# A change to a kernel

A Trainium2 kernel in Tile. Each change is traced through the code before it is run; then its result is given, and at the end why.

## The inputs

From the reference program:

~~~python
D_MODEL = 1024
BATCH = 1
SEQ = 1024
DEPTH = 1
PLE_DIM = 256
BRANCH_WIDTH = D_MODEL // 2
N_BRANCH = 3
FOX_HEAD_DIM = 64
FOX_HEADS = BRANCH_WIDTH // FOX_HEAD_DIM
FOX_WIDTH = FOX_HEADS * FOX_HEAD_DIM
FOX_BLOCK = 128
SC_WIDTH = BRANCH_WIDTH
SC_KERNEL = 3
DN_HEAD_DIM = 128
DN_HEADS = BRANCH_WIDTH // DN_HEAD_DIM
DN_WIDTH = DN_HEADS * DN_HEAD_DIM
DN_CONV = 4
DN_CHUNK = 64
D_FF = 128 * ((8 * D_MODEL // 3 + 127) // 128)
FFN_CONV = 3
EPS = 1e-6
IN_SIZES = (3 * FOX_WIDTH, FOX_HEADS, 3 * SC_WIDTH, 3 * DN_WIDTH, DN_HEADS, DN_HEADS, DN_WIDTH, N_BRANCH * D_MODEL)
IN_WIDTH = sum(IN_SIZES)
kernel_name = 'hybrid_fox_shortconv_gdn_parallel_block'
~~~

The reference program's inputs, by name, type and shape:

~~~text
x: float32 [1, 1024, 1024]
p: float32 [1, 1, 1024, 256]
g_mix: float32 [1, 1024]
w_in: float32 [1, 1024, 8208]
b_fox_f: float32 [1, 8]
fox_q_gain: float32 [1, 64]
fox_k_gain: float32 [1, 64]
sc_conv_w: float32 [1, 3, 512]
dn_conv_w: float32 [1, 4, 1536]
dn_a_log: float32 [1, 4]
dn_dt_bias: float32 [1, 4]
dn_norm_gain: float32 [1, 128]
w_branch: float32 [1, 3, 512, 1024]
w_o: float32 [1, 1024, 1024]
g_ffn: float32 [1, 1024]
w_up: float32 [1, 1024, 5632]
ffn_conv_w: float32 [1, 3, 5632]
w_down: float32 [1, 2816, 1024]
g_ple: float32 [1, 1024]
w_ple_gate: float32 [1, 1024, 1024]
w_ple: float32 [1, 256, 1024]
~~~

## The kernel

This version passes the check below. Parts that the changes do not touch are left out, as marked.

~~~python
from contextlib import ExitStack, contextmanager, nullcontext
import concourse.bass as bass
import concourse.tile as tile
from concourse import mybir
from concourse._compat import with_exitstack
F32 = mybir.dt.float32
F32R = mybir.dt.float32r
AF = mybir.ActivationFunctionType
ALU = mybir.AluOpType
AX = mybir.AxisListType
P = 128
T = 1024
D = 1024
KT = D // P
NF = 22
EPS = 1e-6
BIG = 1e30
LOG2E = 1.4426950408889634
LN2_HI, LN2_LO = 0.693145751953125, 1.4286068203094172e-6
ROUND = 1.5 * 2**23
KEPT = (2, 3)
GROUPS = [KEPT, (0, 1, 4, 5), (6, 8, 10, 7, 9, 11), (12, 13, 14, 15), (16, 18, 20, 17, 19, 21)]
TC_ARGS = dict(schedule_with_timeline_sim=True)
LAG, NDVE, WPOOL = 5, 1, 1
WR, WO, SUMS, SUBS = 2, 5, "gvgv", "vvvvvvg"
PLAIN = 2
MM, PQ, SM1, SM2 = 2, 2, 2, 4
PLAN = {"start": "krr", "tail": "rr", "ahead": "r", "recursion": "rrrrrrrr", "solve": "rrrr",
# ... lines 29 to 37 left out
NB = (slice(0, 512), slice(512, 1024))
C_G1, C_G2, C_G3, C_QG, C_KG, C_SC, C_DN, C_NG, C_FF = 0, 8, 16, 24, 25, 26, 38, 86, 87
NCOL = C_FF + 132
U_FQ, U_FK, U_FV, U_SB, U_SC, U_SV, U_DN, U_Z, U_GT = 0, 4, 8, 12, 16, 20, 24, 36, 40
@with_exitstack
def hybrid_block(ctx: ExitStack, tc: tile.TileContext, I, out, dbg=None):
    nc = tc.nc
    dbg = dbg or {}
    V, S, G, Q = nc.vector, nc.scalar, nc.gpsimd, nc.sync
    uid = [0]
    def nm(s):
        uid[0] += 1
        return f"{s}_{uid[0]}"
    cp = ctx.enter_context(tc.tile_pool(name="cp", bufs=1))
    wp = ctx.enter_context(tc.tile_pool(name="wp", bufs=2))
    xp = ctx.enter_context(tc.tile_pool(name="xp", bufs=16))
    dr = ctx.enter_context(tc.tile_pool(name="dr", bufs=1, space=bass.MemoryType.DRAM))
    scopes, homes = [], {}
    @contextmanager
    def phase(name, psum=None, **roles):
        with ExitStack() as es:
            def pool(n, **k):
                return es.enter_context(tc.tile_pool(name=n, bufs=1, reuse_waits="tile", **k))
            sb = pool(name)
            ps = pool(name + "p", space=bass.MemoryType.PSUM) if psum else None
            old = dict(homes)
            homes.update({r: (sb, n) for r, n in roles.items()})
            homes.update({r: (ps, n) for r, n in (psum or {}).items()})
            scopes.append(sb)
            yield
            scopes.pop()
            homes.clear()
            homes.update(old)
    def pt(tag, bufs, w=512, dt=F32):
        pool, n = homes.setdefault(tag, (scopes[-1], bufs))
        return pool.tile([P, w], dt, tag=tag, name=nm(tag), bufs=n)
    def bank(role):
        pool, n = homes[role]
        return pool.tile([P, 512], F32, tag=role, name=nm(role), bufs=n)
    def mmb():
        return bank("mm")
    def smb():
        return bank("sm")
    def evb():
        return bank("ev")
    def tmp(role="tmp", dt=F32, w=512):
        return pt(role if role in homes else "tmp", 0, 516, dt)[:, 0:w]
    def small(n):
        return cp.tile([P, 8], F32, tag="small", name=nm("small"), bufs=24)[:, 0:n]
    def const(shape, dt, name):
        return cp.tile(shape, dt, tag=name, name=name)
    S.preload_act_table_set("natural_log_exp_and_others")
    cst = const([P, 7, P], F32, "cst")
    cols = const([P, NCOL], F32, "cols")
    rows = const([P, 16], F32, "rows")
    S.dma_start(cols, I["cols"])
    ident, Uf, maskI, maskS, caus, bdf, off32 = (cst[:, i, :] for i in range(7))
    ones_r = const([P, P], F32R, "ones_r")
    def col(i):
        return cols[:, i : i + 1]
    pe = [None]
    def mm(o, l, r, start, stop, more=False):
        pe[0] = nc.tensor.matmul(o, lhsT=l, rhs=r, start=start, stop=stop, skip_group_check=more)
    def split(h, l, x, eng=None):
        S.activation(h, x, AF.Copy)
        (eng or V).tensor_tensor(out=l, in0=x, in1=h.bitcast(F32), op=ALU.subtract)
    weng = [G if WPOOL else V]
    def wraw(src, n=1024):
        wr = wp.tile([P, 1024], F32, tag="wr", name=nm("wr"), bufs=WR)
        Q.dma_start(wr[:, :n], src)
        return wr
    def wsplit(x, eng):
        m = x.shape[-1]
        w = wp.tile([P, 1024], F32R, tag="wo", name=nm("wo"), bufs=WO)
        h, l = w[:, 0:m], w[:, 512 : 512 + m]
        split(h, l, x, eng)
        return h, l
    def wload(src, n=1024, eng=None):
        wr = wraw(src, n)
        return [wsplit(wr[:, c : min(c + 512, n)], eng or weng[0]) for c in range(0, n, 512)]
    def step(ps, w, j, x, nb, first, last):
        h, l = x
        wh, wl = w[j // 4]
        sl = slice(j % 4 * P, j % 4 * P + P)
        mm(ps, wh[:, sl], h[:, NB[nb]], first, False)
        mm(ps, wh[:, sl], l[:, NB[nb]], False, False)
        mm(ps, wl[:, sl], h[:, NB[nb]], False, last)
    def dense(w, kts, mov, evac, koff=0):
        for nb in range(2):
            ps = mmb()
            for j in range(kts):
                step(ps, w, koff + j, mov[j], nb, j == 0, j == kts - 1)
            evac(nb, ps)
    def product(ps, w, xs, more=False):
        wh, wl = w
        for j, x in enumerate(xs):
            sl = slice(j * P, j * P + P)
            h, l = x[:, 0:512], x[:, 512:1024]
            mm(ps, wh[:, sl], h, j == 0 and not more, False, more)
            mm(ps, wh[:, sl], l, False, False, more)
            mm(ps, wl[:, sl], h, False, j == len(xs) - 1, more)
    def operand(x, new):
        o = new()
        split(o[:, 0:512], o[:, 512:1024], x)
        return o
    def moving_sums(b1, b2, new, eng):
        x11, x12, x21, x22 = b1[:, NB[0]], b1[:, NB[1]], b2[:, NB[0]], b2[:, NB[1]]
        t3, t2, t4 = (pt("u", 4) for _ in range(3))
        for e, o, x, y in zip(eng, (t3, x12, t2, t4), (x22, x12, x22, x21), (x12, x11, x12, t2)):
            (G if e == "g" else V).tensor_tensor(out=o, in0=x, in1=y, op=ALU.subtract)
        return {6: operand(t2, new), 5: operand(x12, new), 7: operand(t3, new), 4: operand(t4, new)}
    def wpair(src):
        w = pt("wq", 3, 1024)
        return w, Q.dma_start(w, src).ins
    def stationary(a, b, m):
        a11, a12, a21, a22 = a[:, 0:m], a[:, m : 2 * m], b[:, 0:m], b[:, m : 2 * m]
        s1, s2, s3, s4 = (pt("ws", 3)[:, 0:m] for _ in range(4))
        for e, o, x, y, op in zip(SUMS, (s1, s2, s3, s4), (a21, s1, a11, a12), (a22, a11, a21, s2), (ALU.add,) + (ALU.subtract,) * 3):
            (G if e == "g" else V).tensor_tensor(out=o, in0=x, in1=y, op=op)
        return {k: lambda x=x, e=e: wsplit(x, G if e == "g" else V)
                for k, x, e in zip((1, 4, 2, 6, 3, 7, 5), (a11, a22, a12, s2, s4, s3, s1), SUBS)}
    def seven(pairs, xs):
        old = None
        for new in [*pairs, None]:
            if new:
                w, ev, done = new()
                a, b, c = mmb(), mmb(), mmb()
                s1, u2, v = pt("u", 4), pt("u", 4), pt("u", 4)
                product(a, w[1](), xs[1])
                S.activation(s1, a, AF.Copy)
            if old:
                oa, ob, ou2, ow, oev, odone = old
                product(oa, ow[3](), xs[3], True)
                oev(0, 1, oa)
            if new:
                product(c, w[2](), xs[2])
                ev(0, 0, c, s1)
            if old:
                product(ob, ow[4](), xs[4], True)
                oev(1, 0, ob, ou2)
                odone()
            if new:
                product(a, w[6](), xs[6], True)
                S.activation(u2, a, AF.Copy)
                product(b, w[7](), xs[7])
                product(a, w[5](), xs[5], True)
                S.activation(v, a, AF.Copy)
                ev(1, 1, b, v)
                old = a, b, u2, w, ev, done
    def plain(ws, xs, outs):
        ps = [mmb() for _ in range(4)]
        for k in range(8):
            kt, half = k // 2, k % 2
            for m in range(2):
                wh, wl = ws[2 * m + half]
                sl = slice(kt * P, kt * P + P)
                for nb in range(2):
                    x = xs[half, nb][kt]
                    h, l, o = x[:, 0:512], x[:, 512:1024], ps[2 * m + nb]
                    mm(o, wh[:, sl], h, k == 0, False)
                    mm(o, wh[:, sl], l, False, False)
                    mm(o, wl[:, sl], h, False, k == 7)
        for o, p in zip(outs, ps):
            S.activation(o, p, AF.Copy)
    def rsqrt(ps, scale, neg=False, t=None):
        w = ps.shape[-1]
        y = tmp("y") if w == 512 else small(w)
        if t is None:
            t = tmp("t") if w == 512 else small(w)
        S.activation(t, ps, AF.Ln, scale=scale)
        S.activation(y, t, AF.Exp, scale=-0.5)
        S.activation(t, y, AF.Square)
        V.scalar_tensor_tensor(out=t, in0=t, scalar=(0.5 if neg else -0.5) * scale, in1=ps, op0=ALU.mult, op1=ALU.mult)
        return t, y
    def newton(o, t, y, neg=False):
        V.scalar_tensor_tensor(out=o, in0=t, scalar=-1.5 if neg else 1.5, in1=y, op0=ALU.add, op1=ALU.mult)
    def norm_operand(kt, x, c):
        h, l = (xp.tile([P, T], F32R, tag="xg", name=nm("xg")) for _ in range(2))
        for nb in range(2):
            S.activation(h[:, NB[nb]], x[:, NB[nb]], AF.Copy, scale=col(c + kt))
            V.scalar_tensor_tensor(out=l[:, NB[nb]], in0=x[:, NB[nb]], scalar=col(c + kt),
                                   in1=h.bitcast(F32)[:, NB[nb]], op0=ALU.mult, op1=ALU.subtract)
        return h, l
    def sumsq(acc, x, first, eng=(G, G)):
        for nb in range(2):
            sq = acc[nb] if first else tmp("sq")
            last = S.activation(sq, x[:, NB[nb]], AF.Square).ins
            if not first:
                eng[nb].tensor_tensor(out=acc[nb], in0=acc[nb], in1=sq, op=ALU.add)
        return last
    def make_rstd(acc, between=None):
        r = cp.tile([P, T], F32, tag="rs", name=nm("rs"))
        parts = []
        for nb in range(2):
            h, l = tmp("h", F32R), tmp("l", F32R)
            S.activation(h, acc[nb], AF.Copy)
            V.scalar_tensor_tensor(out=l, in0=acc[nb], scalar=D * EPS / P, in1=h.bitcast(F32),
                                   op0=ALU.add, op1=ALU.subtract)
            parts.append((h, l))
        after = between() if between else None
        for nb in range(2):
            h, l = parts[nb]
            ps = smb()
            with tc.issue_after(after) if after else nullcontext():
                mm(ps, ones_r, h, True, False)
                mm(ps, ones_r, l, False, True)
            newton(r[:, NB[nb]], *rsqrt(ps, 1.0 / D))
        return r
    ydr = [[dr.tile([P, T], F32, tag=f"y{b}{j}", name=f"y{b}{j}") for j in range(4)] for b in range(3)]
    ydn = dr.tile([P, 4, T], F32, tag="ydn", name="ydn")
    qdr = dr.tile([P, 4, T], F32, tag="qdr", name="qdr")
    kdr = dr.tile([P, 4, T], F32, tag="kdr", name="kdr")
    cdr = dr.tile([12, T], F32, tag="cdr", name="cdr")
    vdr = dr.tile([P, 4, T], F32, tag="vdr", name="vdr")
    x2dr, pdr = ([dr.tile([P, T], F32, tag=f"{n}{k}", name=f"{n}{k}") for k in range(8)] for n in ("x2d", "pd"))
    adr = [dr.tile([P, T], F32, tag=f"ad{f}", name=f"ad{f}") for f in range(NF)]
# ... lines 254 to 261 left out
    def first_norm():
# ... lines 263 to 269 left out
        V.tensor_tensor(out=pair[:, :, 1], in0=wsr.rearrange("p (k c) -> p k c", c=16),
                        in1=pair[:, :, 0].bitcast(F32), op=ALU.subtract)
        acc = [pt("acc", 2) for _ in range(2)]
        xr = [pt("xr", 8, T) for _ in range(KT)]
        few, pq, pr_ = ([bank(r) for _ in range(2)] for r in ("sm", "mm", "sm"))
        for kt in range(KT):
# ... lines 276 to 278 left out
            if kt == 0:
                wq = wload(I["win"][U_FQ], eng=V)
            if kt == 2:
                wr, _, _, evac = raw_tile(spare["r"].pop(0), V)
            if kt:
                sumsq(acc, xr[kt - 1], kt == 1, (V, V))
        sumsq(acc, xr[KT - 1], False, (V, V))
        for kt in range(KT):
            for nb in range(2):
# ... lines 288 to 294 left out
        for nb in range(2):
# ... lines 296 to 300 left out
        early[U_FQ] = pq
        rs = make_rstd(acc)
        w, _, _, evac = raw_tile(spare["r"].pop(0))
        for nb in range(2):
# ... lines 305 to 312 left out
        V.tensor_scalar(out=x, in0=x, scalar1=87.0, scalar2=-87.0, op0=ALU.min, op1=ALU.max)
        V.tensor_scalar(out=n, in0=x, scalar1=LOG2E, scalar2=ROUND, op0=ALU.mult, op1=ALU.add)
        V.tensor_scalar(out=n, in0=n, scalar1=-ROUND, scalar2=None, op0=ALU.add)
        V.tensor_scalar(out=k, in0=n, scalar1=127.0, scalar2=None, op0=ALU.add)
        V.tensor_scalar(out=k, in0=k, scalar1=23, scalar2=None, op0=ALU.logical_shift_left)
        V.scalar_tensor_tensor(out=r, in0=n, scalar=-LN2_HI, in1=x, op0=ALU.mult, op1=ALU.add)
        V.scalar_tensor_tensor(out=r, in0=n, scalar=-LN2_LO, in1=r, op0=ALU.mult, op1=ALU.add)
        V.tensor_scalar(out=x, in0=r, scalar1=1.0 / 5040, scalar2=None, op0=ALU.mult)
        for c in (720, 120, 24, 6, 2, 1):
            V.scalar_tensor_tensor(out=x, in0=x, scalar=1.0 / c, in1=r, op0=ALU.add, op1=ALU.mult)
        V.scalar_tensor_tensor(out=x, in0=x, scalar=1.0, in1=k.bitcast(F32), op0=ALU.add, op1=ALU.mult)
    def few_logits(few):
        sm32 = pt("sm32", 1, T)
        for nb, ps in enumerate(few):
            V.tensor_tensor(out=sm32[:32, NB[nb]], in0=ps[:32], in1=rs[:32, NB[nb]], op=ALU.mult)
        pst = smb()
        for t in range(8):
            nc.tensor.transpose(pst[:, t * 32 : t * 32 + 32], sm32[:32, t * P : t * P + P], ident[:32, :32])
        smt = pt("smt", 1, P).rearrange("p (t c) -> p t c", c=16)
        both = pst[:, 0:256].rearrange("p (t k c) -> p t k c", k=2, c=16)
        V.tensor_copy(smt, both[:, :, 0])
        V.tensor_tensor(out=smt, in0=smt, in1=both[:, :, 1], op=ALU.add)
        return smt
    def scalars(smt):
        def flat(tag):
            return pt(tag, 1, 100)
        def byc(t):
            return t[:, 0:96].rearrange("p (c t) -> p c t", t=8)
        def byt(t):
            return t[:, 0:96].rearrange("p (t c) -> p t c", c=12)
        y, ye = flat("Y"), flat("ye")
        Y, Ye = byt(y), byt(ye)
        V.scalar_tensor_tensor(out=Y[:, :, 0:8], in0=smt[:, :, 0:8], scalar=-1.0,
                               in1=rows[:, 0:8].unsqueeze(1).to_broadcast([P, 8, 8]),
                               op0=ALU.mult, op1=ALU.subtract)
        V.tensor_tensor(out=Y[:, :, 8:12], in0=smt[:, :, 12:16],
                        in1=rows[:, 8:12].unsqueeze(1).to_broadcast([P, 8, 4]), op=ALU.add)
        V.scalar_tensor_tensor(out=Ye, in0=Y, scalar=-1.0, in1=Y, op0=ALU.mult, op1=ALU.min)
# ... lines 351 to 354 left out
        V.tensor_scalar(out=z, in0=e, scalar1=2.0, scalar2=None, op0=ALU.add)
        V.reciprocal(z, z)
        V.scalar_tensor_tensor(out=z, in0=z, scalar=2.0, in1=e, op0=ALU.mult, op1=ALU.mult)
        V.scalar_tensor_tensor(out=q, in0=z, scalar=0.25, in1=z, op0=ALU.mult, op1=ALU.mult)
        V.tensor_scalar(out=a, in0=q, scalar1=1.0 / 17, scalar2=None, op0=ALU.mult)
        for c in (15, 13, 11, 9, 7, 5, 3):
            V.scalar_tensor_tensor(out=a, in0=a, scalar=1.0 / c, in1=q, op0=ALU.add, op1=ALU.mult)
        V.scalar_tensor_tensor(out=a, in0=a, scalar=1.0, in1=z, op0=ALU.add, op1=ALU.mult)
        V.scalar_tensor_tensor(out=y[:, 0:96], in0=y[:, 0:96], scalar=0.0, in1=a, op0=ALU.max, op1=ALU.add)
        lf = flat("er")
        V.tensor_scalar(out=byc(lf)[:, 0:8, :], in0=Y[:, :, 0:8].rearrange("p t c -> p c t"), scalar1=-1.0,
                        scalar2=None, op0=ALU.mult)
        V.scalar_tensor_tensor(out=byc(lf)[:, 8:12, :], in0=Y[:, :, 8:12].rearrange("p t c -> p c t"), scalar=-1.0,
                               in1=ye[:, 96:100].unsqueeze(2).to_broadcast([P, 4, 8]), op0=ALU.mult, op1=ALU.mult)
        lfh, lfl = (pt(n, 1, 96, F32R) for n in ("lfh", "lfl"))
        split(lfh, lfl, lf[:, 0:96])
        V.tensor_scalar(out=beta, in0=smt[:, :, 8:12].rearrange("p t c -> p c t"), scalar1=-80.0, scalar2=None,
                        op0=ALU.max)
        S.activation(beta, beta, AF.Exp, scale=-1.0)
        S.activation(beta, beta, AF.Ln, bias=1.0)
        S.activation(beta, beta, AF.Exp, scale=-1.0)
# ... lines 376 to 384 left out
        V.tensor_tensor(out=gall, in0=pg[:, 0:96].rearrange("p (c t) -> p c t", t=8), in1=cpre, op=ALU.add)
# ... lines 386 to 391 left out
        S.activation(eGt, tot[:, 8:12, :], AF.Exp)
        V.tensor_tensor(out=kdx, in0=tot[:, 8:12, :], in1=Gc, op=ALU.subtract)
        S.activation(kdx, kdx, AF.Exp)
        V.scalar_tensor_tensor(out=nbe, in0=eG, scalar=-1.0, in1=beta, op0=ALU.mult, op1=ALU.mult)
    def sq_sum(x, m, eps, q):
        h, l = tmp("h", F32R), tmp("l", F32R)
        S.activation(h, x, AF.Square)
        G.tensor_tensor(out=q, in0=x, in1=x, op=ALU.mult)
        V.scalar_tensor_tensor(out=l, in0=q, scalar=eps, in1=h.bitcast(F32), op0=ALU.add, op1=ALU.subtract)
        ps = evb()
        mm(ps, m, h, True, False)
        mm(ps, m, l, False, True)
        return ps
    def conv_in(nb, prev, k):
        cv = tmp("cv", w=516)
        if nb == 0:
            G.memset(cv[:, 0 : k - 1], 0.0)
        else:
            G.tensor_copy(cv[:, 0 : k - 1], prev[:, 512 : 512 + k - 1])
        return cv
    def conv_out(cv, c0, k):
        o = tmp("o")
        S.activation(o, cv[:, 0:512], AF.Copy, scale=col(c0))
        for i in range(1, k):
            V.scalar_tensor_tensor(out=o, in0=cv[:, i : i + 512], scalar=col(c0 + i), in1=o,
                                   op0=ALU.mult, op1=ALU.add)
        return o
    raw = {}
    def raw_tile(u, eng=None):
        raw[u] = dr.tile([P, T], F32, tag=f"r{u}", name=f"r{u}")
        def f(nb, ps):
            o = tmp("o")
            S.activation(o, ps, AF.Copy)
            Q.dma_start(raw[u][:, NB[nb]], o)
        return wload(I["win"][u], eng=eng), KT, xg, f
    def fox_proj(j):
        def st():
            return pt("st", 10, T, F32R)
        qs, kh, kl, vs = [], [], [], []
        def evac_qk(isq):
            def f(nb, ps):
# ... lines 433 to 440 left out
                def low(o, i, hi):
                    V.scalar_tensor_tensor(out=o, in0=u[i], scalar=g[i], in1=hi.bitcast(F32)[i, s],
                                           op0=ALU.mult, op1=ALU.subtract)
                for e in range(2):
                    a, b = slice(64 * e, 64 * e + 64), slice(64 - 64 * e, 128 - 64 * e)
# ... lines 446 to 454 left out
        def evac_v(nb, ps):
            u = tmp("o")
            V.tensor_tensor(out=u, in0=ps, in1=rs[:, NB[nb]], op=ALU.mult)
            pv = evb()
            for t in range(4):
                nc.tensor.transpose(pv[:, t * P : t * P + P], u[:, t * P : t * P + P], ident)
            p4 = pv.rearrange("p (t h c) -> p t h c", h=2, c=64)
            v4 = vs[nb].rearrange("p t (b c) -> p t b c", c=64)
            S.activation(v4[:, :, 0:4:3, :], p4, AF.Copy)
            V.tensor_tensor(out=v4[:, :, 1:3, :], in0=p4, in1=v4.bitcast(F32)[:, :, 0:4:3, :], op=ALU.subtract)
        def run(kind):
            for o in {"q": (qs,), "k": (kh, kl), "v": (vs,)}[kind]:
                o.extend(st() for _ in range(2))
            if kind == "v":
                vs[:] = [v.rearrange("p (t c) -> p t c", c=256) for v in vs]
            u, f = {"q": (U_FQ, evac_qk(True)), "k": (U_FK, evac_qk(False)), "v": (U_FV, evac_v)}[kind]
            if u + j in early:
                for nb, ps in enumerate(early.pop(u + j)):
                    f(nb, ps)
            else:
                dense(wload(I["win"][u + j]), KT, xg, f)
        return run, (qs, kh, kl, vs)
    def attention_head(j, e):
        hd = 2 * j + e
        cb = pt("cb", 2, T)
        Q.dma_start(cb, cdr[hd].partition_broadcast(P))
        cd = [pt("cd", 2) for _ in range(2)]
        for nb in range(2):
            G.tensor_tensor(out=cd[nb].rearrange("p (t i) -> p t i", i=P), in0=cb[:, NB[nb]].rearrange("p (t i) -> p t i", i=P),
                            in1=caus.unsqueeze(1).to_broadcast([P, 4, P]), op=ALU.add)
        return cb, cd
# ... lines 486 to 525 left out
        py = bank("py")
        def values(i, w, h, l):
            last = i == b
            lv = [vs[(2 * i + k) // 4][:, (2 * i + k) % 4, e * P : e * P + P] for k in range(2)]
            m1 = slice(256, w)
            o1 = py[:, 128:256] if last else py[:, 0:256]
            mm(py[:, 0:256], lv[0], h[:, 0:256], i == 0, False)
            mm(o1, lv[1], h[:, m1], False, False)
            mm(o1, lv[1], l[:, m1], False, False)
            mm(py[:, 0:256], lv[0], l[:, 0:256], False, last)
# ... lines 536 to 551 left out
        V.tensor_tensor(out=yt[a, 0:256], in0=py[a, 0:256], in1=yt[a, 256:512], op=ALU.add)
        Q.dma_start(ydr[0][j][a, 256 * b : 256 * b + 256], yt[a, 0:256])
    eb = [P, 4, P]
    def chunk(t):
        return t.rearrange("p (h i) -> p h i", i=P)
    def hs(h):
        return slice(h * P, h * P + P)
    def dump():
        return pt("dump", 1, P)
    def bc(t, c):
        return t[:, :, c].unsqueeze(2).to_broadcast(eb)
    def cbc(m):
        return m.unsqueeze(1).to_broadcast(eb)
    gdr = {}
    def sigmoid(o):
        sg = tmp("sg")
        V.tensor_scalar(out=sg, in0=o, scalar1=-80.0, scalar2=None, op0=ALU.max)
        S.activation(sg, sg, AF.Exp, scale=-1.0)
        S.activation(sg, sg, AF.Ln, bias=1.0)
        S.activation(sg, sg, AF.Exp, scale=-1.0)
        return sg
    def silu(o):
        sg = sigmoid(o)
        G.tensor_tensor(out=o, in0=o, in1=sg, op=ALU.mult)
        return sg
# ... lines 577 to 579 left out
        def f(nb, ps):
            cv = conv_in(nb, hold.get(0), 4)
            hold[nb] = cv
            V.tensor_tensor(out=cv[:, 3:515], in0=ps, in1=rs[:, NB[nb]], op=ALU.mult)
            o = conv_out(cv, C_DN + 16 * ki + 4 * h, 4)
            sg = silu(o)
            if kind == "k":
                t, y = rsqrt(sq_sum(o, ones_r, EPS / P, sg), 1.0, t=sg)
                G.tensor_tensor(out=o, in0=o, in1=y, op=ALU.mult)
                newton(o, t, o)
            Q.dma_start({"q": qdr, "k": kdr, "v": vdr}[kind][:, h, NB[nb]], o)
        dense(wload(I["win"][U_DN + 4 * ki + h]), KT, xg, f)
    def decay(c, mask, op, sign):
        gb, e = pt("gb", 3), pt("et", 2)
        Q.dma_start(chunk(gb), cdr[8:12, hs(c)].partition_broadcast(P))
        for h in range(4):
            V.scalar_tensor_tensor(out=e[:, hs(h)], in0=gb[:, hs(h)], scalar=Gc[:, h, c : c + 1], in1=mask,
                                   op0=ALU.subtract, op1=op)
        S.activation(e, e, AF.Exp, scale=sign)
        return gb, e
    def dn_solve():
        A, TT = (pt(n, 1, 4096).rearrange("p (x j) -> p x j", j=P) for n in ("A", "TT"))
# ... lines 602 to 613 left out
        LA, TL = pt("LA", 1, 1024), pt("TL", 1, 1024)
# ... lines 615 to 620 left out
        TL = TL.rearrange("p (r c) -> p r c", c=32)
# ... lines 622 to 630 left out
        Ac, Tc = ([x[:, 4 * c : 4 * c + 4, :] for c in range(8)] for x in (A, TT))
        Xs, ws, w2s = [], {}, {}
        def to64(c):
            Xt = pt("X", 8)
# ... lines 635 to 642 left out
            for h in range(4):
                mm(pw[:, hs(h)], A1[:, hs(h)], Xt[:, hs(h)], True, True)
            ws[c] = pt("sw", 2)
            S.activation(ws[c], pw, AF.Copy)
        def add64(c):
            px, pt_ = smb(), smb()
            for h in range(4):
                mm(px[:, hs(h)], Tc[c][:, h, :], ws[c][:, hs(h)], True, True)
            for h in range(4):
                mm(pt_[0:64, h * 64 : h * 64 + 64], ws[c][0:64, h * P : h * P + 64], Tc[c][0:64, h, 0:64], True, True)
            V.tensor_tensor(out=Xs[c], in0=Xs[c], in1=px, op=ALU.subtract)
            t = Tc[c][0:64, :, 0:64]
            V.tensor_tensor(out=t, in0=t, in1=pt_[0:64, 0:256].rearrange("p (h i) -> p h i", i=64), op=ALU.subtract)
        def to128(c):
            p2 = smb()
            for h in range(4):
                mm(p2[0:64, h * 64 : h * 64 + 64], Ac[c][64:128, h, 0:64], chunk(Xs[c])[64:128, h, 64:128], True, True)
            w2s[c] = pt("w2", 2, 256)
            S.activation(w2s[c][0:64], p2[0:64, 0:256], AF.Copy)
        def add128(c):
            p3 = smb()
            for h in range(4):
                f = slice(h * 64, h * 64 + 64)
                mm(p3[0:64, f], Tc[c][0:64, h, 0:64], w2s[c][0:64, f], True, True)
            S.activation(chunk(Xs[c])[0:64, :, 64:128], p3[0:64, 0:256].rearrange("p (h c) -> p h c", c=64),
                         AF.Copy, scale=-1.0)
# ... lines 669 to 681 left out
        V.tensor_tensor(out=chunk(kdt), in0=chunk(pk_), in1=bc(kdx, c), op=ALU.mult)
# ... lines 683 to 685 left out
        V.tensor_tensor(out=chunk(bv), in0=chunk(pv_), in1=bc(beta, c), op=ALU.mult)
# ... lines 687 to 696 left out
        G.tensor_tensor(out=qe, in0=qe, in1=qc, op=ALU.mult)
# ... lines 698 to 700 left out
        V.tensor_tensor(out=pd, in0=ps, in1=et, op=ALU.mult)
# ... lines 702 to 730 left out
    def dn_out(c, Sst, vn, pd, qe):
        po = bank("po")
        for h in range(4):
            if c:
                mm(po[:, hs(h)], qe[:, hs(h)], Sst[:, hs(h)], True, False)
            mm(po[:, hs(h)], pd[:, hs(h)], vn[:, hs(h)], c == 0, True)
        so, s2, ro = small(4), small(4), small(4)
        for h in range(4):
            S.activation(dump(), po[:, hs(h)], AF.Square, accum_out=so[:, h : h + 1])
        V.tensor_scalar(out=s2, in0=ssq_q[:, :, c], scalar1=EPS, scalar2=P * EPS, op0=ALU.add, op1=ALU.mult)
        V.scalar_tensor_tensor(out=so, in0=so, scalar=1.0 / P, in1=s2, op0=ALU.mult, op1=ALU.add)
        newton(ro, *rsqrt(so, 1.0))
        o = pt("on", 1)
        V.tensor_tensor(out=chunk(o), in0=chunk(po), in1=ro.unsqueeze(2).to_broadcast(eb), op=ALU.mult)
        def turn():
            pot = bank("po")
            for h in range(4):
                nc.tensor.transpose(pot[:, hs(h)], o[:, hs(h)], ident)
            yo = pt("yo", 2)
            S.activation(yo, pot, AF.Copy, scale=col(C_NG))
            Q.dma_start(ydn[:, :, hs(c)], chunk(yo))
        return turn
    spare.update({kd: [lambda kd=kd, h=h: dn_tile(kd, h) for h in range(4)] for kd in "kvq"})
    marks = []
    def mark():
        marks.append(pe[0].ins)
    def filler(kinds, back=LAG):
        for k in kinds:
            if spare.get(k):
                with tc.issue_after(marks[max(0, len(marks) - 1 - back)]):
                    f = spare[k].pop(0)
                    f() if k != "r" else dense(*raw_tile(f))
    with phase("fx", psum=dict(mm=MM, ev=1), cv=3, o=4, sg=2, h=1, l=1, y=1,
               smt=1, Y=1, ye=1, en=1, er=1, Yz=1, Yq=1, lfh=1, lfl=1):
        with phase("f0", psum=dict(sm=5), tmp=8):
            rs, few = first_norm()
            smt = few_logits(few)
        with phase("f1", psum=dict(sm=SM1, py=1, pq=PQ)):
            proj = [fox_proj(0)]
            for k in "qk":
# ... lines 771 to 792 left out
            filler(PLAN["tail"])
        with phase("f2", psum=dict(sm=SM2, po=1), X=8, et=2):
            mark()
            filler(PLAN["ahead"], 0)
            with phase("f2s"):
                Xs = dn_solve()
                mark()
                filler(PLAN["solve"], 1)
            with phase("f2t"):
                preps = [dn_prep(0), dn_prep(1)]
                Ss, vns = [None], []
# ... lines 804 to 810 left out
                        turn = dn_out(c - 1, Ss[c - 1], vns[c - 1], *preps[c - 1][3:])
                    if c < 8:
                        if c:
                            turn()
                        if 2 <= c + 1 < 8:
                            preps.append(dn_prep(c + 1))
                        filler(PLAN["steps"][c], 1)
                filler("r" * len(spare["r"]), 0)
                with tc.issue_after(pe[0].ins):
                    turn()
    weng[0] = V
    def xgt():
        return xp.tile([P, T], F32R, tag="xg", name=nm("xg"))
    def big(dt=F32):
        return pt("a", 16, T, dt)
    with phase("la", psum=dict(mm=6, sm=2), a=16, wq=3):
        with phase("me", tmp=9, sg=4, yr=4):
            def yr(w=T):
                return pt("yr", 4, T + 4)[:, 0:w]
            def mul(o, x, y):
                V.tensor_tensor(out=o, in0=x, in1=y, op=ALU.mult)
            def load(d):
                t = yr()
                Q.dma_start(t, d)
                return t
            def short_conv(j):
                c, v, cv = load(raw[U_SC + j]), load(raw[U_SV + j]), yr(T + 2)
                V.memset(cv[:, 0:2], 0.0)
                t = cv[:, 2 : T + 2]
                mul(t, c, v)
                mul(t, t, rs)
                mul(t, t, rs)
                S.activation(c, cv[:, 0:T], AF.Copy, scale=col(C_SC + 3 * j))
                for i in (1, 2):
                    V.scalar_tensor_tensor(out=c, in0=cv[:, i : i + T], scalar=col(C_SC + 3 * j + i), in1=c,
                                           op0=ALU.mult, op1=ALU.add)
                b = load(raw[U_SB + j])
                mul(c, c, b)
                mul(c, c, rs)
                Q.dma_start(ydr[1][j], c)
            def dn_gated(j):
                z, y, sg = load(raw[U_Z + j]), load(ydn[:, j, :]), yr()
                mul(z, z, rs)
                S.activation(sg, z, AF.Sigmoid)
                mul(z, z, sg)
                mul(y, y, z)
                Q.dma_start(ydr[2][j], y)
            fox = [big() for _ in range(4)]
            for j in range(4):
                Q.dma_start(fox[j], ydr[0][j])
            for dt in range(8):
                gdr[dt] = dr.tile([P, T], F32, tag=f"g{dt}", name=f"g{dt}")
                def ev_g(nb, ps, dt=dt):
                    g = tmp()
                    mul(g, ps, rs[:, NB[nb]])
                    S.activation(g, g, AF.Sigmoid)
                    Q.dma_start(gdr[dt][:, NB[nb]], g)
                dense(wload(I["win"][U_GT + 8 + dt]), KT, xg, ev_g)
                (short_conv, dn_gated)[dt // 4](dt % 4)
            merged = [big() for _ in range(8)]
            for b in range(3):
                ys = []
                for j in range(4):
                    y, h, l = load(ydr[b][j]) if b else fox[j], xgt(), xgt()
                    split(h, l, y)
                    ys.append((h, l))
                for d2 in range(4):
                    sgs = {}
                    for dt in (2 * d2, 2 * d2 + 1):
                        for nb in range(2):
                            g = sgs[dt, nb] = pt("sg", 4)
                            Q.dma_start(g, (gdr[dt] if b == 1 else raw[U_GT + 8 * b + dt])[:, NB[nb]])
                            if b != 1:
                                mul(g, g, rs[:, NB[nb]])
                                S.activation(g, g, AF.Sigmoid)
                    w = wload(I["wbr"][4 * b + d2])
                    for dt in (2 * d2, 2 * d2 + 1):
                        def ev_b(nb, ps, dt=dt):
                            m = merged[dt][:, NB[nb]]
                            if b == 0:
                                V.tensor_tensor(out=m, in0=ps, in1=sgs[dt, nb], op=ALU.mult)
                                return
                            t = sgs[dt, nb]
                            V.tensor_tensor(out=t, in0=ps, in1=t, op=ALU.mult)
                            (V if b == 2 and dt > 5 else G).tensor_tensor(out=m, in0=m, in1=t, op=ALU.add)
                        dense(w, 4, ys, ev_b, koff=4 * (dt % 2))
            mh = []
            for dt in range(8):
                h, l = big(F32R), xgt()
                for nb in range(2):
                    split(h[:, NB[nb]], l[:, NB[nb]], merged[dt][:, NB[nb]])
                mh.append((h, l))
            tc.keep_in_program_order(S.preload_act_table_set("natural_log_exp_and_others"))
            acc = [tmp() for _ in range(2)]
            x2s = []
            def ev_o(nb, ps, x2):
                V.tensor_tensor(out=x2[:, NB[nb]], in0=ps, in1=x2[:, NB[nb]], op=ALU.add)
            for dt in range(8):
                x2s.append(big())
                Q.dma_start(x2s[dt], I["xT"][dt])
                if dt == 0:
                    continue
                if dt == 1:
                    ws = [wload(I["wo"][i]) for i in range(2)]
                    ps = [mmb() for _ in range(4)]
                    for kt in range(KT):
                        for i in range(4):
                            step(ps[i], ws[i // 2], kt, mh[kt], i % 2, kt == 0, kt == KT - 1)
                    for i in range(4):
                        ev_o(i % 2, ps[i], x2s[i // 2])
                else:
                    dense(wload(I["wo"][dt]), KT, mh, lambda nb, ps, x2=x2s[dt]: ev_o(nb, ps, x2))
                for i in (0, 1) if dt == 1 else (dt,):
                    summed = sumsq(acc, x2s[i], i == 0, (V, G))
                    Q.dma_start(x2dr[i], x2s[i])
            ph = []
            for k in range(2):
                pr_, h, l = yr(), xgt(), xgt()
                Q.dma_start(pr_, I["pT"][k])
                split(h, l, pr_)
                ph.append((h, l))
            wple = {}
            def ple(dts):
                for dt in dts:
                    if dt % 4 == 0:
                        wple[dt // 4] = wload(I["wple"][dt // 4])
                    def ev_p(nb, ps, dt=dt):
                        t = pt("sg", 4)
                        S.activation(t, ps, AF.Copy)
                        Q.dma_start(pdr[dt][:, NB[nb]], t)
                    dense(wple[dt // 4], 2, ph, ev_p, koff=2 * (dt % 4))
                return pe[0].ins
            rs2 = make_rstd(acc, lambda: ple(range(3)))
            ple(range(3, 8))
            first = [wpair(I["wup"][0])[0], wpair(I["wup"][NF])[0]]
            with tc.issue_after(summed):
                first = [wsplit(x, V) for w in first for x in (w[:, 0:512], w[:, 512:1024])]
        with phase("up"):
            def taps(cv, c0):
                o = pt("o", 3, T)
                S.activation(o, cv[:, 0:T], AF.Copy, scale=col(c0))
                for i in (1, 2):
                    V.scalar_tensor_tensor(out=o, in0=cv[:, i : i + T], scalar=col(c0 + i), in1=o,
                                           op0=ALU.mult, op1=ALU.add)
                return o
            stored = []
            def padded():
                cs = pt("cg", 2, T + 4), pt("cw", 2, T + 4)
                for c in cs:
                    G.memset(c[:, 0:2], 0.0)
                return cs
            def spans(*cs):
                return [c[:, 2 + 512 * nb : 514 + 512 * nb] for c in cs for nb in range(2)]
            acts, ahead = {}, {}
            def fetch(f):
                acts[f], ins = wpair(adr[f])
                return ins
            def gated(f, cg, cv):
                if f == NF - 1:
                    with tc.issue_after(stored[-1]):
                        for g in GROUPS[1][:3]:
                            fetch(g)
                        for dt in range(8):
                            ahead[dt] = big()
                            Q.dma_start(ahead[dt], x2dr[dt])
                o = taps(cg, C_FF + 3 * f)
                sg = cg[:, 2 : T + 2]
                S.activation(sg, o, AF.Sigmoid)
                G.tensor_tensor(out=sg, in0=o, in1=sg, op=ALU.mult)
                o = taps(cv, C_FF + 3 * (NF + f))
                V.tensor_tensor(out=o, in0=o, in1=sg, op=ALU.mult)
                if f in KEPT:
                    acts[f] = xgt(), xgt()
                    split(*acts[f], o)
                else:
                    stored.append(Q.dma_start(adr[f], o).ins)
            def up(f):
                w = stationary(wpair(I["wup"][f])[0], wraw(I["wup"][NF + f]), 512)
                cs = padded()
                def ev(m, nb, ps, more=None):
                    o = cs[m][:, 2 + 512 * nb : 514 + 512 * nb]
                    if more is None:
                        S.activation(o, ps, AF.Copy)
                    else:
                        V.tensor_tensor(out=o, in0=ps, in1=more, op=ALU.add)
                return w, ev, lambda: gated(f, *cs)
            halves = {(h, nb): [] for h in range(2) for nb in range(2)}
            for k in range(4):
                for h in range(2):
                    x = x2s[k + 4 * h]
                    V.scalar_tensor_tensor(out=x, in0=x, scalar=col(C_G2 + k + 4 * h), in1=rs2, op0=ALU.mult, op1=ALU.mult)
                    for nb in range(2):
                        halves[h, nb].append(operand(x[:, NB[nb]], xgt))
            xs = {1: halves[0, 0], 2: halves[1, 0], 3: halves[1, 1], 4: [], 5: [], 6: [], 7: []}
            for f in range(PLAIN):
                cg, cv = padded()
                if f:
                    wa, wb = wpair(I["wup"][f])[0], wpair(I["wup"][NF + f])[0]
                    first = [wsplit(x, V) for x in (wa[:, 0:512], wa[:, 512:1024], wb[:, 0:512], wb[:, 512:1024])]
                plain(first, halves, spans(cg, cv))
                gated(f, cg, cv)
                for k in (2 * f, 2 * f + 1):
                    for i, t in moving_sums(x2s[k], x2s[k + 4], lambda: big(F32R), "vvvv").items():
                        xs[i].append(t)
            seven([lambda f=f: up(f) for f in range(PLAIN, NF)], xs)
        x2 = [ahead[dt] for dt in range(8)]
        with phase("do", u=4, ws=3):
            def act(f):
                if f in KEPT:
                    return
                if f not in acts:
                    ahead["ins"] = fetch(f)
                h, l = xgt(), xgt()
                split(h, l, acts[f])
                acts[f] = h, l
            def down(f, c0):
                xs = {k: [] for k in range(1, 8)}
                room = [xgt] * 6 + [lambda: big(F32R)] * 8 + [lambda: pt("bx", 7, T, F32R)] * 7
                def new():
                    return room.pop()()
                for i in range(3):
                    b1, b2 = (fetch(k) and acts[k] for k in (f[i], f[i + 3]))
                    for k, x in ((1, b1[:, NB[0]]), (2, b2[:, NB[0]]), (3, b2[:, NB[1]])):
                        xs[k].append(operand(x, new))
                    for k, t in moving_sums(b1, b2, new, "vvvv").items():
                        xs[k].append(t)
                def pair(d2):
                    w = [wraw(I["wdn"][:, c : c + 768], 768) for c in range(c0 + 1536 * d2, c0 + 1536 * d2 + 1536, 768)]
                    def ev(m, nb, ps, more=None):
                        o = x2[2 * d2 + m][:, NB[nb]]
                        V.tensor_tensor(out=o if more is None else more, in0=ps, in1=o if more is None else more, op=ALU.add)
                        if more is not None:
                            (G if m == nb else V).tensor_tensor(out=o, in0=o, in1=more, op=ALU.add)
                    return stationary(*w, 384), ev, lambda: None
                seven([lambda d2=d2: pair(d2) for d2 in range(4)], xs)
            c0 = 0
            for g in GROUPS:
                n = len(g)
                if n == 6:
                    down(g, c0)
                    c0 += 6144
                    continue
                for f in g:
                    act(f)
                for d2 in range(4):
                    w = wload(I["wdn"][:, c0 : c0 + 256 * n], 256 * n)
                    c0 += 256 * n
                    for dt in (2 * d2, 2 * d2 + 1):
                        def ev(nb, ps, dt=dt):
                            V.tensor_tensor(out=x2[dt][:, NB[nb]], in0=ps, in1=x2[dt][:, NB[nb]], op=ALU.add)
                        dense(w, n, [acts[f] for f in g], ev, koff=n * (dt % 2))
        with phase("ple", tmp=8, sg=4):
            acc = [tmp() for _ in range(2)]
            xg3 = []
            for dt in range(8):
                sumsq(acc, x2[dt], dt == 0)
                xg3.append(norm_operand(dt, x2[dt], C_G3))
            rs3 = make_rstd(acc)
            for dt in range(8):
                def ev_f(nb, ps, dt=dt):
                    part = pt("sg", 4)
                    with tc.issue_after(ahead["ins"]):
                        Q.dma_start(part, pdr[dt][:, NB[nb]])
                    gs, n = tmp(), 256 if (dt, nb) == (7, 1) else 512
                    for c in range(0, 512, n):
                        g, s = gs[:, c : c + n], slice(512 * nb + c, 512 * nb + c + n)
                        V.tensor_tensor(out=g, in0=ps[:, c : c + n], in1=rs3[:, s], op=ALU.mult)
                        S.activation(g, g, AF.Sigmoid)
                        V.tensor_tensor(out=g, in0=part[:, c : c + n], in1=g, op=ALU.mult)
                        V.tensor_tensor(out=g, in0=g, in1=x2[dt][:, s], op=ALU.add)
                        Q.dma_start(out[dt][:, s], g)
                dense(wload(I["wpg"][dt]), KT, xg3, ev_f)
    for n, o in dbg.items():
        if n.startswith("y"):
            for j in range(4):
                Q.dma_start(o[j], ydr[int(n[1])][j])
def layout(inputs):
    import numpy as np
    a = {k: np.asarray(v) for k, v in inputs.items()}
    f32 = np.float32
    def units(w, kt):
        m = w.shape[1] // P
        return np.ascontiguousarray(w.reshape(kt, P, m, P).transpose(2, 1, 0, 3).reshape(m, P, kt * P))
    w_in = a["w_in"][0]
    big = [w_in[:, 0:1536], w_in[:, 1544:3080], w_in[:, 3080:4616], w_in[:, 4624:8208]]
    small = np.concatenate([w_in[:, 1536:1544], w_in[:, 4616:4624]], axis=1)
    o = {}
    o["xT"] = np.ascontiguousarray(a["x"][0].T.reshape(KT, P, T))
    o["pT"] = np.ascontiguousarray(a["p"][0, 0].T.reshape(2, P, T))
    o["win"] = np.concatenate([units(w, KT) for w in big], axis=0)
    o["wsm"] = np.ascontiguousarray(small.reshape(KT, P, 16).transpose(1, 0, 2).reshape(P, KT * 16))
    wb = a["w_branch"][0].reshape(3, 4, P, 4, 2, P)
    o["wbr"] = np.ascontiguousarray(wb.transpose(0, 3, 2, 4, 1, 5).reshape(12, P, 1024))
    o["wo"] = units(a["w_o"][0], KT)
    o["wup"] = units(a["w_up"][0], KT)
    wd = a["w_down"][0].reshape(NF, P, 4, 2, P)
    o["wdn"] = np.ascontiguousarray(np.concatenate(
        [wd[list(g)].transpose(1, 2, 3, 0, 4).reshape(P, -1) for g in GROUPS], axis=1))
    o["wpg"] = units(a["w_ple_gate"][0], KT)
    wp = a["w_ple"][0].reshape(2, P, 2, 4, P)
    o["wple"] = np.ascontiguousarray(wp.transpose(2, 1, 3, 0, 4).reshape(2, P, 1024))
    def cols(v):
        return v.reshape(-1, P).T
    def taps(w):
        k, c = w.shape
        return w.reshape(k, c // P, P).transpose(2, 1, 0).reshape(P, -1)
    o["cols"] = np.ascontiguousarray(np.concatenate([
        cols(a["g_mix"][0]), cols(a["g_ffn"][0]), cols(a["g_ple"][0]),
        cols(np.concatenate([a["fox_q_gain"][0]] * 2)), cols(np.concatenate([a["fox_k_gain"][0]] * 2)),
        taps(a["sc_conv_w"][0]), taps(a["dn_conv_w"][0]), cols(a["dn_norm_gain"][0]), taps(a["ffn_conv_w"][0]),
    ], axis=1))
    row = np.concatenate([a["b_fox_f"][0], a["dn_dt_bias"][0], a["dn_a_log"][0]])
    o["rows"] = np.ascontiguousarray(np.broadcast_to(row, (P, 16)))
    i, j = np.arange(P)[:, None], np.arange(P)[None, :]
    z = f32(0)
    o["cst"] = np.stack([
        (i == j).astype(f32), (i <= j).astype(f32),
        np.where(j >= i, f32(BIG), f32(-BIG)), np.where(j < i, f32(-BIG), f32(BIG)), np.where(j <= i, z, f32(BIG)),
        (i // 64 == j // 64).astype(f32),
        ((i // 64 == j // 64) & (i // 32 == j // 32 + 1)).astype(f32),
    ], axis=1).astype(f32)
    return o
def kernel(**inputs):
    import numpy as np
    import concourse.bacc as bacc
    from concourse.bass_utils import run_bass_kernel_spmd
    arrays = layout(inputs)
    nc = bacc.Bacc("TRN2", target_bir_lowering=False, num_devices=1, dynamic_dma_scratch_size=1024)
    I = {n: nc.dram_tensor(n, a.shape, F32, kind="ExternalInput").ap() for n, a in arrays.items()}
    out = nc.dram_tensor("outT", (KT, P, T), F32, kind="ExternalOutput").ap()
    with tile.TileContext(nc, **TC_ARGS) as tc:
        hybrid_block(tc, I, out)
    r = run_bass_kernel_spmd(nc, [arrays], core_ids=[0])
    got = np.asarray(r.results[0]["outT"])
    return np.ascontiguousarray(got.reshape(D, T).T).reshape(1, T, D)
~~~

## The check

Each version is built for the chip and then run in the instruction-level simulator with its race detector on. The run must end, and the outputs must be finite and agree with the reference within bounds. A version can fail by a data race, a semaphore race, a deadlock, NaN or inf, wrong values, a read of memory that it has not written, or a refusal by the build. The simulator fills memory that was never written with NaN and refuses most reads of bytes that still belong to an earlier tile. Tile gives a tile its slot at its first write; tiles of one tag take their slots in the order in which the code first writes them, while other ready work may be reordered; a deadlock over slots is found when the kernel is built.

## Change 1, to the kernel above

~~~diff
--- before.py
+++ after.py
@@ -140,18 +140,18 @@
         o = new()
         split(o[:, 0:512], o[:, 512:1024], x)
         return o
-    def moving_sums(b1, b2, new, eng):
+    def moving_sums(b1, b2, new, tag="u"):
         x11, x12, x21, x22 = b1[:, NB[0]], b1[:, NB[1]], b2[:, NB[0]], b2[:, NB[1]]
-        t3, t2, t4 = (pt("u", 4) for _ in range(3))
-        for e, o, x, y in zip(eng, (t3, x12, t2, t4), (x22, x12, x22, x21), (x12, x11, x12, t2)):
-            (G if e == "g" else V).tensor_tensor(out=o, in0=x, in1=y, op=ALU.subtract)
-        return {6: operand(t2, new), 5: operand(x12, new), 7: operand(t3, new), 4: operand(t4, new)}
+        t3, t2 = (pt(tag, 4) for _ in range(2))
+        for o, x, y in ((t3, x22, x12), (x12, x12, x11), (t2, x22, x12), (x21, x21, t2)):
+            V.tensor_tensor(out=o, in0=x, in1=y, op=ALU.subtract)
+        return {6: operand(t2, new), 5: operand(x12, new), 7: operand(t3, new), 4: operand(x21, new)}
     def wpair(src):
         w = pt("wq", 3, 1024)
         return w, Q.dma_start(w, src).ins
     def stationary(a, b, m):
         a11, a12, a21, a22 = a[:, 0:m], a[:, m : 2 * m], b[:, 0:m], b[:, m : 2 * m]
-        s1, s2, s3, s4 = (pt("ws", 3)[:, 0:m] for _ in range(4))
+        s1, s2, s3, s4 = (pt("ws", 3, m) for _ in range(4))
         for e, o, x, y, op in zip(SUMS, (s1, s2, s3, s4), (a21, s1, a11, a12), (a22, a11, a21, s2), (ALU.add,) + (ALU.subtract,) * 3):
             (G if e == "g" else V).tensor_tensor(out=o, in0=x, in1=y, op=op)
         return {k: lambda x=x, e=e: wsplit(x, G if e == "g" else V)
@@ -1010,11 +1010,11 @@
                 plain(first, halves, spans(cg, cv))
                 gated(f, cg, cv)
                 for k in (2 * f, 2 * f + 1):
-                    for i, t in moving_sums(x2s[k], x2s[k + 4], lambda: big(F32R), "vvvv").items():
+                    for i, t in moving_sums(x2s[k], x2s[k + 4], lambda: big(F32R)).items():
                         xs[i].append(t)
             seven([lambda f=f: up(f) for f in range(PLAIN, NF)], xs)
         x2 = [ahead[dt] for dt in range(8)]
-        with phase("do", u=4, ws=3):
+        with phase("do", u=4, ws=3, mt=2, bx=5, wd=2):
             def act(f):
                 if f in KEPT:
                     return
@@ -1025,22 +1025,24 @@
                 acts[f] = h, l
             def down(f, c0):
                 xs = {k: [] for k in range(1, 8)}
-                room = [xgt] * 6 + [lambda: big(F32R)] * 8 + [lambda: pt("bx", 7, T, F32R)] * 7
+                room = [xgt] * 8 + [lambda: big(F32R)] * 8 + [lambda: pt("bx", 5, T, F32R)] * 5
                 def new():
                     return room.pop()()
                 for i in range(3):
                     b1, b2 = (fetch(k) and acts[k] for k in (f[i], f[i + 3]))
                     for k, x in ((1, b1[:, NB[0]]), (2, b2[:, NB[0]]), (3, b2[:, NB[1]])):
                         xs[k].append(operand(x, new))
-                    for k, t in moving_sums(b1, b2, new, "vvvv").items():
+                    for k, t in moving_sums(b1, b2, new, "mt").items():
                         xs[k].append(t)
                 def pair(d2):
-                    w = [wraw(I["wdn"][:, c : c + 768], 768) for c in range(c0 + 1536 * d2, c0 + 1536 * d2 + 1536, 768)]
+                    c = c0 + 1536 * d2
+                    w = pt("wd", 2, 768), wraw(I["wdn"][:, c + 768 : c + 1536], 768)
+                    Q.dma_start(w[0], I["wdn"][:, c : c + 768])
                     def ev(m, nb, ps, more=None):
                         o = x2[2 * d2 + m][:, NB[nb]]
                         V.tensor_tensor(out=o if more is None else more, in0=ps, in1=o if more is None else more, op=ALU.add)
                         if more is not None:
-                            (G if m == nb else V).tensor_tensor(out=o, in0=o, in1=more, op=ALU.add)
+                            V.tensor_tensor(out=o, in0=o, in1=more, op=ALU.add)
                     return stationary(*w, 384), ev, lambda: None
                 seven([lambda d2=d2: pair(d2) for d2 in range(4)], xs)
             c0 = 0
@@ -1060,10 +1062,11 @@
                             V.tensor_tensor(out=x2[dt][:, NB[nb]], in0=ps, in1=x2[dt][:, NB[nb]], op=ALU.add)
                         dense(w, n, [acts[f] for f in g], ev, koff=n * (dt % 2))
         with phase("ple", tmp=8, sg=4):
+            tc.keep_in_program_order(S.preload_act_table_set("natural_log_exp_and_others"))
             acc = [tmp() for _ in range(2)]
             xg3 = []
             for dt in range(8):
-                sumsq(acc, x2[dt], dt == 0)
+                sumsq(acc, x2[dt], dt == 0, (V, V))
                 xg3.append(norm_operand(dt, x2[dt], C_G3))
             rs3 = make_rstd(acc)
             for dt in range(8):
~~~

### Trace

1. The diff, in its order.
   - `moving_sums`: the engine string becomes a scratch tag. Two scratch tiles (t3, t2) replace three, and the fourth difference overwrites `x21`, which lies in `b2`.
   - `stationary`: the "ws" tiles become m wide instead of 512 cut to m.
   - "up": the call loses "vvvv" and uses tag "u".
   - "do": new homes mt=2, bx=5, wd=2; `room` becomes 8 xg, 8 "a", 5 "bx".
   - `pair`: the first weight half loads into a "wd" tile by its own DMA, and the GpSimd add becomes Vector.
   - "ple": an activation-table preload is added, and the `sumsq` additions move to Vector.

2. Arithmetic of `moving_sums`. Old order: t3 = x22-x12, x12 = x12-x11, t2 = x22-x12(new), t4 = x21-t2. New order: the same four, the last being `(x21, x21, t2)`. The values match, and operand 4 now comes from `x21`. Is the old x21 needed afterwards? In "up", `halves` already split every half of x2s into xg tiles before the loop over f, and x2 for the residual is reloaded from `x2dr` through `ahead`. In `down`, `operand(x, new)` for `(2, b2[:, NB[0]])` is written before `moving_sums`, so Tile orders its reads ahead of the overwrite. An exact in-place Vector subtract has identical input and output patterns, so no shifted overlap arises. Values are right.

3. Slot lifetimes of "a" in "up". The change lengthens the life of b2: before, x2s[k+4] had its last access at t4 = x21-t2; now its last access is the final `operand(x21, new)`. `big` is `pt("a", 16, T, dt)`, and the home comes from `phase("la", ..., a=16, ...)`, so 16 slots exist. What occupies them on entry to "up"? `x2s.append(big())` ran eight times, so 8 slots hold x2s. The earlier fox, merged and mh h-tiles had their last reads by the end of the `wo` products, so the other 8 come free.

4. How many new "a" tiles are needed? `PLAIN = 2`, and `for k in (2 * f, 2 * f + 1)` gives k = 0, 1, 2, 3. Each call makes four operands with `lambda: big(F32R)`, 16 in all. They are stored in xs[4] to xs[7], which `seven` reads for every f from 2 to 21 (`xs[4]`, `xs[6]`, `xs[7]`, `xs[5]`). None can be released before those products, which come later in program order. Each operand occupies one whole [P, T] tile (h in the left half, l in the right).

5. Old code by hand.
   - k=0 and k=1: 8 operands fill the 8 free slots. x2s[0], [4], [1], [5] then come free.
   - k=2: 4 operands take those four slots; x2s[2] and x2s[6] come free.
   - k=3: operands 6 and 5 take those two. Operand 5 is the last reader of x2s[3], and x2s[7] ended at t4. Operands 7 and 4 take these two slots.
   Total: exactly 16 operands in 16 slots, with no spare.

6. New code by hand.
   - k=0: x2s[0] and x2s[4] are released after the four operands, which have slots. k=1 likewise.
   - k=2: its four operands use the four released slots; x2s[2] and x2s[6] come free after operands 5 and 4.
   - k=3: the dict evaluates 6, 5, 7, 4. `operand(t2, new)` takes one slot and `operand(x12, new)` the next. x2s[3] then has no further reader, so `operand(t3, new)` takes its slot.
   - `operand(x21, new)` is left. Live now: 15 operands plus x2s[7], which is 16.
   Its first write is `S.activation(h, x, AF.Copy)` with h in the new tile and x in x2s[7]; the subtract `l = x - h` also reads x2s[7].

7. Can another slot come free? x2s[7] can be released only after that activation and subtract, which need the new tile's slot. Every one of the 15 operands waits for `seven`, whose products need xs[4] with its fourth entry, the very operand that lacks a slot. The `ahead[dt] = big()` tiles are created at f = NF-1, later still, and hold nothing yet. Reordering by the scheduler does not help: the 16 operands must coexist before product 4 for f=2 can finish with four entries, and the last one reads x2s[7], so 17 tiles must be held at once in 16 slots. Could the last operand land somewhere else? The `new` in "up" is only `big`. No path closes this, so it is a slot cycle.

8. The same question in `down`. b1 and b2 are "wq" tiles with three slots; operands go to bx, "a" or xg. The in-place x21 holds the "wq" slot a little longer, but operand 4 does not need a "wq" slot. `room` has 8+8+5 = 21 entries, against 3 x 7 = 21 pops, and pops run bx, then "a", then xg. The eight "a" operands join the eight `ahead` tiles for 16. This place is sound.

9. "mt" has two slots and t3 and t2 are both released after their operands, so each call reuses them. "u" in "up" needs two of four. "wd" is written by its own DMA before `stationary` reads it, with matching columns c to c+768, and `wraw` takes c+768 to c+1536. "ws" at m = 512 in "up" and 384 in "do" matches the slices used.

10. Space in "do": bx falls by 2 x 4 KiB and ws by 3 x 512 B (9.5 KiB in all), while mt adds 2 x 2 KiB and wd 2 x 3 KiB (10 KiB). Growth is 0.5 KiB; the total cannot be formed from the printed lines.

11. Engine moves: `V.tensor_tensor` on x2 and `more` uses SBUF operands, legal for Vector. In "ple" the (V, V) additions use SBUF too. The preload takes the same form as the one in "me", kept in program order; it changes no data.

12. Weighing. The values in step 2 and the "do" changes hold. Step 7 is met on every schedule: the last `operand(x21, new)` for k=3 needs a 17th "a" tile, since its source x2s[7] cannot be released before it is read. The forecast is a slot deadlock, found when the kernel is built; a refusal for space over 0.5 KiB ranks far behind it.

Verdict before the run: it deadlocks (chance of passing: 4 in 100).

### Result

The version deadlocked.

~~~text
DeadlockException: Deadlock detected!
Tile a_2186_11479 (needed by I-11480, InstActivation from kernel.py::102) is waiting for a slot of tag 'a' of pool 'la' (bufs=16); all of that tag's slots are held by a_2056_10792, a_2151_11280, a_2152_11283, a_2153_11286, a_2154_11289, a_2157_11298, a_2158_11301, a_2159_11304, a_2160_11307, a_2177_11452, a_2178_11455, a_2179_11458, a_2180_11461, a_2183_11470, a_2184_11473, a_2185_11476.
Tile cw_2238_11746 (needed by I-11748, InstMemset from kernel.py::960) is waiting for a slot of tag 'cw' of pool 'up' (bufs=2); all of that tag's slots are held by cw_2194_11495, cw_2213_11597.
Tile cg_2237_11745 (needed by I-11747, InstMemset from kernel.py::960) is waiting for a slot of tag 'cg' of pool 'up' (bufs=2); all of that tag's slots are held by cg_2193_11494, cg_2212_11596.
Tile wq_2325_12320 (needed by I-12321, InstDMACopy from kernel.py::151) is waiting for a slot of tag 'wq' of pool 'la' (bufs=3); all of that tag's slots are held by wq_2256_11882, wq_2279_12028, wq_2302_12174.
Tile ws_2261_11889 (needed by I-11893, InstTensorTensor from kernel.py::156) is waiting for a slot of tag 'ws' of pool 'up' (bufs=3); all of that tag's slots are held by ws_2258_11886, ws_2259_11887, ws_2260_11888.
Tile u_2244_11754 (needed by I-11880, InstActivation from kernel.py::184) is waiting for a slot of tag 'u' of pool 'up' (bufs=4); all of that tag's slots are held by u_2199_11502, u_2218_11604, u_2242_11752, u_2243_11753.
Tile mm_2266_11900 (needed by I-11939, InstMatmult from kernel.py::100) is waiting for a slot of tag 'mm' of pool 'lap' (bufs=6); all of that tag's slots are held by mm_2196_11499, mm_2215_11601, mm_2239_11749, mm_2240_11750, mm_2241_11751, mm_2264_11898.
Tile wo_2276_11980 (needed by I-11981, InstActivation from kernel.py::102) is waiting for a slot of tag 'wo' of pool 'wp' (bufs=5); all of that tag's slots are held by wo_2223_11654, wo_2248_11803, wo_2271_11920, wo_2272_11936, wo_2273_11952.
[cut]
~~~

## Trying a fix

Steps 6 and 7 found this: a_2186_11479 is operand 4 of k=3. Of the 16 holders, a_2056_10792 is its source x2s[7] and the other 15 are operands. Operand 7 reads scratch t3, so taking x2s[7]'s slot last breaks the cycle.

~~~diff
--- before.py
+++ after.py
@@ -146,5 +146,5 @@
         for o, x, y in ((t3, x22, x12), (x12, x12, x11), (t2, x22, x12), (x21, x21, t2)):
             V.tensor_tensor(out=o, in0=x, in1=y, op=ALU.subtract)
-        return {6: operand(t2, new), 5: operand(x12, new), 7: operand(t3, new), 4: operand(x21, new)}
+        return {6: operand(t2, new), 5: operand(x12, new), 4: operand(x21, new), 7: operand(t3, new)}
     def wpair(src):
         w = pt("wq", 3, 1024)
~~~

At k=3 two "a" slots are free for operands 6 and 5; operand 4 takes x2s[3]'s slot, then operand 7 takes x2s[7]'s. Sixteen suffice, and the keys keep values in their lists. In "do" only one pair of pops swaps between "a" and xg. The main risks are the unseen space total, 0.5 KiB larger, and a fault hidden behind this deadlock. Chance of passing: 86 in 100.

The patched version passed the check.

The passing run confirms the cause. The patch cures the fault with sixteen slots and adds no tile: the change stays whole, in-place `x21` in "up" included, and only operands 4 and 7 swap their order of first write. t3 is held until the last operand, in "u" or "mt". The patched version was not run on a chip. The code shows no other place to mend.

## Why change 1 failed

The rule is in the code's counts: a tile keeps its slot until its last accessor, and tiles of one tag are first written in the order of the code. Before the change t4 was a "u" tile, so x2s[7] ended at the subtraction and its slot was free for one of the last operands. An operand may take that slot only if its source lies elsewhere.

On a chip. The build stops while the instructions are being ordered, so no program exists and nothing reaches a chip.

The trace in hindsight. The forecast was right. Steps 4 to 7 decided it, and they hold: 16 operands against 16 slots, the last one reading a half of x2s[7].

The 0.5 KiB growth of step 10 is settled by the patched version, which keeps mt=2, bx=5 and wd=2 and builds. It also keeps the in-place `x21` in `down`, so step 8's view that this place is sound holds under the check, there with operands 4 and 7 swapped. The preload and the engine moves of step 11 stayed as the change wrote them and passed too.

To carry over. When a scratch result is moved in place into a tile of a pool whose slots are all spoken for, recount the live tiles at every trip, the last one included: the source may now outlive the moment when its slot was to serve the operand made from it.
